# A change to a kernel

A Trainium2 kernel in Tile for eight cores. Each change is traced through the code before it is run; then its result is given, and at the end why.

## The inputs

From the reference program:

~~~python
D_MODEL = 1024
BATCH = 1
SEQ = 2048
DEPTH = 1
PLE_DIM = 256
RWKV_HEADS = 8
RWKV_HEAD_DIM = 64
RWKV_WIDTH = RWKV_HEADS * RWKV_HEAD_DIM
DECAY_LORA = 64
AAA_LORA = 64
MV_LORA = 32
GATE_LORA = 128
LNX_EPS = 64e-5
SWA_Q_HEADS = 8
SWA_KV_HEADS = 2
SWA_HEAD_DIM = 64
SWA_GROUP = SWA_Q_HEADS // SWA_KV_HEADS
SWA_WIDTH = SWA_Q_HEADS * SWA_HEAD_DIM
SWA_KV_WIDTH = SWA_KV_HEADS * SWA_HEAD_DIM
WINDOW = 128
BLOCK = 128
ATTN_SCALE = 1.0 / math.sqrt(SWA_HEAD_DIM)
REL_BUCKETS = 32
REL_MAX_DIST = 128
MIX_WIDTH = RWKV_WIDTH + SWA_WIDTH
D_FF = 4 * D_MODEL
NORM_EPS = 1e-6
RWKV_COLS = 3 * RWKV_WIDTH + DECAY_LORA + AAA_LORA + GATE_LORA
SWA_COLS = SWA_WIDTH + 2 * SWA_KV_WIDTH
IN_COLS = RWKV_COLS + SWA_COLS
kernel_name = "hymba_rwkv7_swa_sink_hybrid"
_drawn_inputs = setup_float32
def setup_float32(seed: int = 0) -> dict:
    key = jax.random.key(0)
    ks = iter(jax.random.split(key, 40))
    f32 = jnp.float32
    def nrm(shape, scale):
        return jax.random.normal(next(ks), shape, f32) * scale
    def gain(shape):
        return 1.0 + nrm(shape, 0.05)
    L, Lm1 = DEPTH, DEPTH - 1
    return {
        "x": nrm((BATCH, SEQ, D_MODEL), 1.0),
        "p": nrm((DEPTH, BATCH, SEQ, PLE_DIM), 1.0),
        "norm_mix_g": gain((L, D_MODEL)),
        "w_in": nrm((L, D_MODEL, IN_COLS), D_MODEL ** -0.5),
        "mu_shift": jax.random.uniform(next(ks), (L, RWKV_COLS), f32),
        "w0": jax.random.uniform(next(ks), (L, RWKV_WIDTH), f32, -5.0, 0.0),
        "w_up": nrm((L, DECAY_LORA, RWKV_WIDTH), 0.1),
        "a0": nrm((L, RWKV_WIDTH), 0.1),
        "a_up": nrm((L, AAA_LORA, RWKV_WIDTH), 0.5 * AAA_LORA ** -0.5),
        "g_up": nrm((L, GATE_LORA, RWKV_WIDTH), GATE_LORA ** -0.5),
        "vres_down": nrm((Lm1, D_MODEL, MV_LORA), D_MODEL ** -0.5),
        "mu_vres": jax.random.uniform(next(ks), (Lm1, MV_LORA), f32),
        "v0": 1.0 + nrm((Lm1, RWKV_WIDTH), 0.1),
        "vres_up": nrm((Lm1, MV_LORA, RWKV_WIDTH), 0.5 * MV_LORA ** -0.5),
        "k_k": 0.85 + nrm((L, RWKV_WIDTH), 0.05),
        "k_a": 1.0 + nrm((L, RWKV_WIDTH), 0.05),
        "r_k": nrm((L, RWKV_HEADS, RWKV_HEAD_DIM), 0.1),
        "lnx_g": gain((L, RWKV_WIDTH)),
        "lnx_b": nrm((L, RWKV_WIDTH), 0.01),
        "sinks": nrm((L, SWA_Q_HEADS), 1.0),
        "rel_bias": nrm((REL_BUCKETS, SWA_Q_HEADS), 0.5),
        "w_out": nrm((L, MIX_WIDTH, D_MODEL), MIX_WIDTH ** -0.5),
        "norm_mlp_g": gain((L, D_MODEL)),
        "w_ff_up": nrm((L, D_MODEL, D_FF), D_MODEL ** -0.5),
        "w_ff_down": nrm((L, D_FF, D_MODEL), D_FF ** -0.5),
        "ple_proj": nrm((L, PLE_DIM, D_MODEL), PLE_DIM ** -0.5),
        "ple_norm_g": gain((L, D_MODEL)),
        "ple_gate": nrm((L, D_MODEL, D_MODEL), D_MODEL ** -0.5),
        "final_norm_g": gain((D_MODEL,)),
    }
def setup_float32(seed=0):
    import zlib
    import numpy as np
    out = dict(_drawn_inputs(seed))
    spreads = {}
    factors = {'w_up': 3.183,
     'a0': 3.799,
     'k_k': 14.715,
     'k_a': 2.73,
     'lnx_g': 3.455,
     'lnx_b': 30.276,
     'sinks': 8.0,
     'ple_norm_g': 3.36,
     'rel_bias': 3.228}
    for name, (base, spread) in spreads.items():
        noise = np.random.default_rng([zlib.crc32(name.encode()), seed]).standard_normal(out[name].shape)
        drawn = base * np.exp(spread * noise) if base else spread * noise
        out[name] = __import__('jax').numpy.asarray(drawn.astype(out[name].dtype))
    for name, factor in factors.items():
        out[name] = (out[name] * factor).astype(out[name].dtype)
    return out
def setup_inputs():
    return {k: jnp.asarray(v).astype(jnp.bfloat16) for k, v in setup_float32(0).items()}
~~~

## The kernel

This version passes the check below. Parts that the changes do not touch are left out, as marked.

~~~python
import math
from contextlib import ExitStack
import ml_dtypes
import numpy as np
import concourse.bass as bass
from concourse import mybir
from concourse.libnrt import PhysicalAddress, get_dma_mask_from_physical, logical_to_physical_core_id
F32 = mybir.dt.float32
BF = mybir.dt.bfloat16
ACT = mybir.ActivationFunctionType
OP = mybir.AluOpType
AX = mybir.AxisListType
GROUPS = [list(range(8))]
DBG = None
NEG = -1.0e30
NEWTON = 2
def input_shard_spec():
    return {}
def _constants():
    i = np.arange(128)
    same64 = (i[:, None] // 64) == (i[None, :] // 64)
    same16 = (i[:, None] // 16) == (i[None, :] // 16)
# ... lines 23 to 30 left out
    scan = np.tile((np.arange(256) % 64 != 0) * 1.0, (128, 1))
# ... lines 32 to 45 left out
    return big.astype(ml_dtypes.bfloat16), hot2.astype(ml_dtypes.bfloat16), flag
def _route(arm):
    node = arm.node_id_4 & 1
    first = arm.logical - arm.logical % 8
    phys = [logical_to_physical_core_id(first + r, node, trn_type="TRN2") for r in range(8)]
    masks = [get_dma_mask_from_physical(p, phys[0]) for p in phys]
    me = arm.logical % 8
    assert phys[me] == arm.pa.phys
    return me, phys[0], masks[me], sum(bin(m).count("1") for m in masks)
def kernel(tc, ins, outs):
    nc = tc.nc
# ... lines 57 to 60 left out
    wd = nc.dram_tensor("relvec", [8, 768], BF, kind="Internal")
    pid = nc.sync.partition_id()
    V, S, G, PE = nc.vector, nc.scalar, nc.gpsimd, nc.tensor
    def dbg(name, ap):
        if DBG is not None:
            d = nc.dram_tensor("dbg_" + name, list(ap.shape), ap.dtype, kind="Internal")
            nc.sync.dma_start(out=d[tuple(slice(None) for _ in ap.shape)], in_=ap)
            DBG.append("dbg_" + name)
    with (
        tc.sbuf_pool(name="keep", bufs=1) as kp,
        tc.sbuf_pool(name="wA", bufs=5) as wp,
        tc.psum_pool(name="ps", bufs=1) as pp,
        ExitStack() as xpx,
    ):
        pools = {}
        def bank(name="b", dt=F32, tag=None):
            tag, bufs = pools[tag or pools["tag"]]
            return pools["pool"].tile([128, 512] if dt == F32 else [128, 1024], dt, name=name, tag=tag, bufs=bufs)
        def use(tag):
            pools["tag"] = tag
# ... lines 81 to 87 left out
        xin = kp.tile([128, 2, 1024], BF, name="xin")
        W = rp.tile([128, 2, 4, 4, 128], BF, name="W")
        BK = rp.tile([128, 4, 4, 2, 64], BF, name="BK")
        AR = rp.tile([128, 4, 4, 2, 64], BF, name="AR")
        xh = W[:, 0, 0:2].rearrange("p a c t -> p (a c t)")
        xd = ins["x"][0]
        cb = kp.tile([128, 1280], BF, name="cb")
        ident, center, ones = cb[:, 0:128], cb[:, 128:256], cb[:, 256:384]
        mmk, ndk, adk, aok, scanm, flip = cb[:, 384:512], cb[:, 512:640], cb[:, 640:768], cb[:, 768:896], cb[:, 896:1152], cb[:, 1152:1280]
        flag = kp.tile([128, 10], F32, name="flag")
        pr = kp.tile([58, 128], BF, name="pr")
# ... lines 99 to 104 left out
        def row(eng, nm):
            src = ins[nm][0]
            if nm == "r_k":
                src = src.rearrange("h d -> (h d)")
            n = dict(rows)[nm]
            eng.dma_start(out=pr[off[nm] : off[nm] + n, :], in_=src.rearrange("(b p) -> b p", p=128))
        wtiles = [wp.tile([128, 8, 512], BF, name=f"win{i}", tag="w8k") for i in range(5)]
# ... lines 112 to 114 left out
        def load_win(gi):
            c = order[gi]
            t = wtiles[gi // 2][:, :, (gi % 2) * 256 : (gi % 2) * 256 + 256]
            nc.sync.dma_start(out=t, in_=win_d[:, :, c : c + 256])
            for half in range(2):
                wcol[c + 128 * half] = t[:, :, half * 128 : half * 128 + 128]
        lw = rp.tile([128, 2, 512], BF, name="lw")
        V.memset(lw[:], 0.0)
        gup = rp.tile([128, 512], BF, name="gup")
        hot = rp.tile([33, 768], BF, name="hot")
        rb = rp.tile([33, 8], BF, name="rb")
        snk = rp.tile([128, 8], BF, name="snk")
        pin = rp.tile([128, 2, 256], BF, name="pin")
        gple = rp.tile([128, 1024], BF, name="gple")
        gfin = kp.tile([128, 1024], BF, name="gfin")
        wple = rp.tile([128, 2, 1024], BF, name="wple")
        V.memset(rb[:], NEG)
        for t in range(2):
            nc.sync.dma_start(out=xin[:, t], in_=xd[bass.ds(pid * 256 + t * 128, 128), :])
        nc.sync.dma_start(out=xh, in_=xd[bass.ds((pid * 256 + 1920) % 2048, 128), :])
        S.dma_start(out=cb[:], in_=big_d[:, :])
        row(S, "norm_mix_g")
        row(S, "mu_shift")
        row(S, "w0")
        nc.sync.dma_start(out=flag[:], in_=flag_d[bass.ds(pid, 1), :].to_broadcast([128, 10]))
        row(G, "a0")
        row(G, "k_k")
# ... lines 142 to 144 left out
        load_win(1)
        row(nc.sync, "lnx_g")
        row(nc.sync, "lnx_b")
        row(nc.sync, "norm_mlp_g")
        load_win(2)
        nc.sync.dma_start(out=lw[0:64, 0], in_=ins["w_up"][0])
        nc.sync.dma_start(out=lw[64:128, 1], in_=ins["a_up"][0])
        nc.sync.dma_start(out=gup[:], in_=ins["g_up"][0])
        load_win(3)
        for gi in range(4, 10):
            load_win(gi)
        nc.sync.dma_start(out=hot[:], in_=hot_d[:, :])
        nc.sync.dma_start(out=rb[0:32, :], in_=ins["rel_bias"][:, :])
        nc.sync.dma_start(out=snk[:], in_=ins["sinks"][0:1, :].to_broadcast([128, 8]))
        nc.sync.dma_start(out=pin[:], in_=ins["p"][0, 0][bass.ds(pid * 256, 256), :].rearrange("(t p) f -> p t f", p=128))
        nc.sync.dma_start(out=wple[:], in_=ins["ple_proj"][0].rearrange("(k p) f -> p k f", p=128))
        nc.sync.dma_start(out=gple[:], in_=ins["ple_norm_g"][0:1, :].to_broadcast([128, 1024]))
        nc.sync.dma_start(out=gfin[:], in_=ins["final_norm_g"][:].unsqueeze(0).to_broadcast([128, 1024]))
        def stream(pool, tag, src, rows_, i, bufs):
            t = pool.tile([128, 8, 512] if not rows_ else [128, 4, 1024], BF, name="wst", tag=tag, bufs=bufs)
            nc.sync.dma_start(out=t[:], in_=src[:, i * 4 : i * 4 + 4, :] if rows_ else src[:, :, i * 512 : i * 512 + 512])
            return t[:]
        wout_d = ins["w_out"][0].rearrange("(k p) f -> p k f", p=128)
# ... lines 168 to 172 left out
        prm = kp.tile([128, 58], F32, name="prm")
# ... lines 174 to 176 left out
        nhalf = kp.tile([128, 8], F32, name="nhalf")
        V.memset(nhalf[:], -0.5)
        I32 = mybir.dt.int32
        def rstd(out, in_, eps, scale=1.0):
            n = out.free_size() if hasattr(out, "free_size") else int(np.prod(out.shape[1:]))
            nw = kp.tile([128, 3, 16], F32, name="nw", bufs=3)
# ... lines 183 to 194 left out
        def rstdp(out, in_, eps):
            G.tensor_scalar(out=out, in0=in_, scalar1=eps, scalar2=None, op0=OP.add)
            G.tensor_tensor(out=out, in0=out, in1=nhalf[:, 0 : out.shape[1]], op=OP.pow)
        def par(nm, i):
            return prm[:, off[nm] + i : off[nm] + i + 1]
        prx = kp.tile([128, 40], F32, name="prx")
# ... lines 201 to 207 left out
        rkm = rp.tile([128, 4, 128], BF, name="rkm")
        for j in range(4):
            V.tensor_scalar(out=rkm[:, j], in0=ones, scalar1=par("r_k", j), scalar2=None, op0=OP.mult)
        if True:
            ss = kp.tile([128, 3], F32, name="ss")
            rs = kp.tile([128, 3], F32, name="rs")
            junk = BK[:, 0:2].rearrange("p a c b t -> p (a c b t)")
            dg = sp.tile([128, 3, 128], BF, name="dg")
# ... lines 216 to 227 left out
            hT = rp.tile([128, 8, 384], BF, name="hT")
# ... lines 229 to 236 left out
            def proj(blk, out):
                b = bank("zb")
                w = wcol[blk * 128]
                for k in range(8):
                    PE.matmul(b[:, 0:257], lhsT=w[:, k], rhs=hT[:, k, 127:384], start=(k == 0), stop=(k == 7))
                m = sp.tile([128, 256], BF, name="zm", bufs=2)
                S.mul(out=m[:], in_=b[:, 0:256], mul=par("mu_shift", blk))
                V.scalar_tensor_tensor(out=out, in0=b[:, 1:257], scalar=prx[:, blk : blk + 1], in1=m[:], op0=OP.mult, op1=OP.add)
            xwa = rp.tile([128, 256], BF, name="xwa")
            xg = rp.tile([128, 256], BF, name="xg")
# ... lines 247 to 251 left out
            vT = rp.tile([128, 4, 256], BF, name="vT")
            Pend = rp.tile([128, 4, 4], F32, name="Pend")
            E = rp.tile([128, 4, 256], BF, name="E")
            Fb = rp.tile([128, 4, 256], BF, name="Fb")
            GT = rp.tile([128, 4, 4, 64], BF, name="GT")
            BKT = rp.tile([128, 4, 4, 128], BF, name="BKT")
            UV = rp.tile([128, 2, 4, 4, 64], BF, name="UV")
            Rf = rp.tile([128, 4, 4, 64], BF, name="Rf")
            idp = rp.tile([128, 4, 4, 64], BF, name="idp")
            Rg = rp.tile([128, 4, 256], BF, name="Rg")
            Z = rp.tile([128, 5, 4, 128], BF, name="Z")
            XK = rp.tile([128, 4, 4, 128], BF, name="XK")
            zero = rp.tile([128, 512], BF, name="zero")
# ... lines 265 to 268 left out
            idr = rp.tile([128, 4, 64], BF, name="idr")
            for h in range(2):
                q = slice(h * 64, h * 64 + 64)
                G.tensor_copy(out=idr[q], in_=ident[q, q].unsqueeze(1).to_broadcast([64, 4, 64]))
                G.tensor_copy(out=Z[q, 0, :, 64:128], in_=idr[q])
            NDt = [sp.tile([128, 4, 128], BF, name=f"ND{c}") for c in range(4)]
            ABt = [sp.tile([128, 4, 128], BF, name=f"AB{c}") for c in range(4)]
            PPt = [sp.tile([128, 256], BF, name=f"PP{c}") for c in range(2)]
# ... lines 277 to 281 left out
            def ch(ap):
                return ap.rearrange("p (c t) -> p c t", c=4)
            def m4(out, lhsT, rhs, start=True, stop=True):
                for c in range(4):
                    PE.matmul(out[:, c * 128 : c * 128 + 128], lhsT=lhsT[:, c], rhs=rhs[:, c], start=start, stop=stop, skip_group_check=True)
            def v4(b):
                return b[:].rearrange("p (j t) -> p j t", j=4)
            cnt = [0]
            def evict(out, in_):
                cnt[0] += 1
                if cnt[0] % 2:
                    V.tensor_copy(out=out, in_=in_)
                else:
                    S.copy(out=out, in_=in_)
            tags = dict(AD="t1", A4="t1", ET="t1", N2="t3", X0="t3", X3="t3", A2="t4", X1="t4", AO="t6", X2="t6")
            D4t = [sp.tile([128, 4, 128], BF, name=f"D4{c}") for c in range(4)]
            for c in range(4):
                G.memset(D4t[c][:], 0.0)
            def sol(name):
                return sp.tile([128, 4, 128], BF, name=name, tag=tags[name], bufs=4)
# ... lines 302 to 316 left out
            def cstep(j, name, lhsT, rhs, add=None, block=None):
# ... lines 318 to 324 left out
                t = None if block is not None else sp.tile([128, 4, 64], BF, name=name, tag="c" + name, bufs=4)[:]
                for q in half if block is not None else [slice(0, 128)]:
                    dst = block[q, :, q] if block is not None else t
                    if j % 2:
# ... lines 329 to 333 left out
                return t if block is None else block[:]
            half = [slice(0, 64), slice(64, 128)]
            def prep_a(j):
                def tt(name, dt=BF):
                    return sp.tile([128, 256], dt, name=name, bufs=2)
# ... lines 339 to 360 left out
                rf = sp.tile([128, 4], F32, name="rnf", bufs=2)
                rnb = sp.tile([128, 4], BF, name="rnb", bufs=2)
# ... lines 363 to 366 left out
                rn2 = sp.tile([128, 4, 64], BF, name="rn2", bufs=2)
# ... lines 368 to 394 left out
            def front(j):
                ND, AB = NDt[j], ABt[j]
# ... lines 397 to 401 left out
                bkp = sp.tile([128, 4, 128], BF, name="bkp", bufs=2)
# ... lines 403 to 409 left out
                D1 = sp.tile([128, 4, 64], BF, name="D1", bufs=4)
# ... lines 411 to 427 left out
                AD, AO = sol("AD")[:], sol("AO")[:]
# ... lines 429 to 431 left out
            def x0(j, m):
                bx = bank("x0_b", tag=("sol", "prep")[j % 2])
                for c in range(4):
                    for h in range(2):
                        q = half[h]
                        PE.matmul(bx[q, c * 128 : c * 128 + 64], lhsT=AR[:, j, c, 0, :], rhs=ident[:, q], start=True, stop=True, skip_group_check=True)
                        PE.matmul(bx[q, c * 128 + 64 : c * 128 + 128], lhsT=W[:, h, j, c, 0:64], rhs=UV[:, h, j, c, :], start=True, stop=True, skip_group_check=True)
                m["X0"] = sol("X0")[:]
                (S.copy if j % 2 else V.tensor_copy)(out=m["X0"], in_=v4(bx))
# ... lines 441 to 471 left out
            wv8 = rp.tile([8, 768], BF, name="wv8")
# ... lines 473 to 477 left out
            biasN = rp.tile([128, 8, 256], BF, name="biasN")
            biasT = rp.tile([128, 2, 8, 128], BF, name="biasT")
# ... lines 480 to 482 left out
            biasP = rp.tile([128, 8, 128], BF, name="biasP")
# ... lines 484 to 507 left out
            qT = rp.tile([128, 4, 256], BF, name="qT")
# ... lines 509 to 514 left out
            kTT = rp.tile([128, 2, 384], BF, name="kTT")
# ... lines 516 to 522 left out
            va = rp.tile([128, 3, 2, 66], BF, name="va")
# ... lines 524 to 531 left out
            LZ = xp.tile([128, 4, 4, 64], BF, name="LZ")
            snd = xp.tile([128, 4, 128], BF, name="snd")
            allz = xp.tile([128, 8, 4, 128], BF, name="allz")
            nmx = rp.tile([128, 2, 2, 4], BF, name="nmx")
            nsk = rp.tile([128, 2, 4], BF, name="nsk")
            esk = rp.tile([128, 2, 2, 4], F32, name="esk")
            swT = kp.tile([128, 4, 256], BF, name="swT")
            Sp = xp.tile([128, 8, 4, 64], BF, name="Sp")
            S0 = xp.tile([128, 4, 64], BF, name="S0")
            V.tensor_scalar(out=nsk[:], in0=snk[:].rearrange("p (j h) -> p h j", h=2), scalar1=-1.0, scalar2=None, op0=OP.mult)
            def local_states():
                for c2 in range(2):
                    b = bank("lz_b", tag="sol")
                    for i in range(2):
                        for j in range(4):
                            for h in range(2):
                                q = half[h]
                                col = i * 256 + j * 64
                                PE.matmul(b[q, col : col + 64], lhsT=BKT[:, j, c2 * 2 + i, q], rhs=UV[:, h, j, c2 * 2 + i, :], start=True, stop=True, skip_group_check=True)
                    evict(LZ[:, c2 * 2 : c2 * 2 + 2], b[:].rearrange("p (c j t) -> p c j t", c=2, j=4))
# ... lines 552 to 568 left out
            def logits(tb, jj):
                bs = [bank("lg_b", tag="swa") for h in range(2)]
                for h in range(2):
                    hs = slice(h + 4 * jj, h + 4 * jj + 3, 2)
                    b3 = bs[h][:].rearrange("p (j t) -> p j t", j=2)
                    if tb == 0:
# ... lines 575 to 590 left out
            def probs(tb, kb):
                if kb == 0:
                    PTs[tb] = rp.tile([128, 2, 2, 512], BF, name="PT", bufs=2)
                PT = PTs[tb]
# ... lines 595 to 607 left out
            def pv(tb):
                PT = PTs[tb]
                so = sos[tb] = xp.tile([128, 4, 2, 64], BF, name="so", bufs=2)
                for h in range(2):
# ... lines 612 to 616 left out
                    den = xp.tile([128, 4], F32, name="den", bufs=2)
# ... lines 618 to 620 left out
            def swt(tb):
                b = bank("swt_b", BF, tag="swa")
                for j in range(4):
                    PE.transpose(b[:, j * 128 : j * 128 + 128], sos[tb][:, j].rearrange("p h d -> p (h d)"), ident)
                S.copy(out=swT[:, :, tb * 128 : tb * 128 + 128], in_=b[:, 0:512].rearrange("p (j t) -> p j t", j=4))
            Y = []
            def local_outputs():
                Y.extend([bank("yE", tag="prep"), bank("yO", tag="prep")])
                for h in range(2):
                    PE.matmul(Y[h][:], lhsT=zero[:, 0:128], rhs=zero[:], start=True, stop=False, skip_group_check=True)
                for c in range(4):
                    t0 = (c % 2) * 64
                    for h in range(2):
                        for j in range(4):
                            col = (c // 2) * 256 + j * 64
                            PE.matmul(Y[h][t0 : t0 + 64, col : col + 64], lhsT=W[:, h, j, c, 64:128], rhs=UV[:, h, j, c, :], start=False, stop=False, skip_group_check=True)
            def state_outputs(c):
                t0 = (c % 2) * 64
                for j in range(4):
                    for h in range(2):
                        q = half[h]
                        col = (c // 2) * 256 + j * 64
                        PE.matmul(Y[h][t0 : t0 + 64, col : col + 64], lhsT=Rf[q, j, c, :], rhs=Z[q, c, j, 0:64], start=False, stop=False, skip_group_check=True)
            def carry_queries(c):
                b = bank("rg_b", tag="swa")
                b2 = bank("rg_b", tag="swa")
                bq = [b, b2]
                for j in range(4):
                    for h in range(2):
                        q = half[h]
                        PE.matmul(bq[h][q, j * 64 : j * 64 + 64], lhsT=Z[q, c, j, 64:128], rhs=Rf[q, j, c, :], start=True, stop=True)
                for h in range(2):
                    q = half[h]
                    (S.copy if h else V.tensor_copy)(out=Rg[q, :, c * 64 : c * 64 + 64], in_=bq[h][q, 0:256].rearrange("p (j t) -> p j t", j=4))
# ... lines 655 to 665 left out
                    q = half[h]
                    (S.copy if h else V.tensor_copy)(out=Sp[q, r + 1], in_=bp[h][q, 0:256].rearrange("p (j t) -> p j t", j=4))
                if r == 1:
                    V.tensor_scalar(out=S0[:], in0=allz[:, 0, :, 0:64], scalar1=flag[:, 3:4], scalar2=None, op0=OP.mult)
                V.scalar_tensor_tensor(out=S0[:], in0=Sp[:, r + 1], scalar=flag[:, 3 + r : 4 + r], in1=S0[:], op0=OP.mult, op1=OP.add)
            def carried_outputs():
                for tb in range(2):
                    for j in range(4):
                        for h in range(2):
                            q = half[h]
                            col = tb * 256 + j * 64
                            if tb:
                                PE.matmul(Y[h][:, col : col + 64], lhsT=Rg[q, j, 128:256], rhs=S0[q, j, :], start=False, stop=True, skip_group_check=True)
                            else:
                                PE.matmul(Y[h][0:64, col : col + 64], lhsT=Rf[q, j, 0, :], rhs=S0[q, j, :], start=False, stop=True, skip_group_check=True)
                                PE.matmul(Y[h][64:128, col : col + 64], lhsT=Rg[q, j, 64:128], rhs=S0[q, j, :], start=False, stop=True, skip_group_check=True)
            yT = kp.tile([128, 4, 256], BF, name="yT")
            yhs = {}
            def norm():
                sqy = xp.tile([128, 2, 8, 64], F32, name="sqy")
                vs = xp.tile([128, 2, 2, 4], F32, name="vs")
                for h in range(2):
                    S.activation(out=sqy[:, h], in_=Y[h][:].rearrange("p (j t) -> p j t", j=8), func=ACT.Square, scale=0.125)
                for h in range(2):
                    V.tensor_reduce(out=vs[:, h].rearrange("p a j -> p (a j)"), in_=sqy[:, h], axis=AX.X, op=OP.add)
                vsf = vs[:].rearrange("p h a j -> p (h a j)")
                rstd(vsf, vsf, 64e-5)
                for tb in range(2):
                    yhs[tb] = xp.tile([128, 4, 2, 64], BF, name="yh", bufs=2)
                    for h in range(2):
                        y3 = Y[h][:, tb * 256 : tb * 256 + 256].rearrange("p (j t) -> p j t", j=4)
                        V.tensor_mul(out=yhs[tb][:, :, h, :], in0=y3, in1=vs[:, h, tb].unsqueeze(2).to_broadcast([128, 4, 64]))
            def gate(tb):
                b = bank("yt_b", BF, tag="prep")
                for j in range(4):
                    PE.transpose(b[:, j * 128 : j * 128 + 128], yhs[tb][:, j].rearrange("p h d -> p (h d)"), ident)
                tsl = slice(tb * 128, tb * 128 + 128)
                V.tensor_mul(out=yT[:, :, tsl], in0=b[:, 0:512].rearrange("p (j t) -> p j t", j=4), in1=E[:, :, tsl])
                V.tensor_add(out=yT[:, :, tsl], in0=yT[:, :, tsl], in1=Fb[:, :, tsl])
            x1 = xp.tile([128, 2, 1024], F32, name="x1")
            uT = xp.tile([128, 8, 256], BF, name="uT")
            sc = xp.tile([128, 8], F32, name="sc")
            jk = xp.tile([128, 1024], BF, name="jk")
            ep = kp.tile([128, 2, 1024], BF, name="ep")
            def embed(tb):
                b = bank("pT_b", BF, tag="prep")
                for k in range(2):
                    PE.transpose(b[:, k * 128 : k * 128 + 128], pin[:, tb, k * 128 : k * 128 + 128], ident)
                pT = xp.tile([128, 2, 128], BF, name="pT", bufs=2)
                V.tensor_copy(out=pT[:], in_=b[:, 0:256].rearrange("p (k t) -> p k t", k=2))
                es = xp.tile([128, 2], F32, name="es", bufs=2)
                bs = []
                for n in range(2):
                    b = bank("e_b", tag="prep")
                    for k in range(2):
                        PE.matmul(b[:], lhsT=pT[:, k], rhs=wple[:, k, n * 512 : n * 512 + 512], start=(k == 0), stop=(k == 1))
                    S.activation(out=jk[:, 0:512], in_=b[:], func=ACT.Square, scale=1.0 / 32.0, accum_out=es[:, n : n + 1])
                    bs.append(b)
                G.tensor_add(out=es[:, 0:1], in0=es[:, 0:1], in1=es[:, 1:2])
                rstdp(es[:, 0:1], es[:, 0:1], 1e-6)
                G.tensor_scalar(out=es[:, 0:1], in0=es[:, 0:1], scalar1=0.5, scalar2=None, op0=OP.mult)
                for n in range(2):
                    V.scalar_tensor_tensor(out=ep[:, tb, n * 512 : n * 512 + 512], in0=bs[n][:], scalar=es[:, 0:1], in1=gple[:, n * 512 : n * 512 + 512], op0=OP.mult, op1=OP.mult)
            ob = {}
            def outproj(part, tb):
                tsl = slice(tb * 128, tb * 128 + 128)
                for n in range(2):
                    if part == 0:
                        ob[tb, n] = bank("o_b", tag=("sol", "swa")[tb])
                    b = ob[tb, n]
                    for k in range(4):
                        src = (yT if part else swT)[:, k, tsl]
                        PE.matmul(b[:], lhsT=src, rhs=wout[n][:, k if part else k + 4], start=(part == 0 and k == 0), stop=(part == 1 and k == 3))
            def residual(tb):
                for n in range(2):
                    nsl = slice(n * 512, n * 512 + 512)
                    V.tensor_add(out=x1[:, tb, nsl], in0=ob[tb, n][:], in1=xin[:, tb, nsl])
                    S.activation(out=jk[:, nsl], in_=x1[:, tb, nsl], func=ACT.Square, scale=1.0 / 32.0, accum_out=sc[:, tb * 2 + n : tb * 2 + n + 1])
                s0 = sc[:, tb * 2 : tb * 2 + 1]
                G.tensor_add(out=s0, in0=s0, in1=sc[:, tb * 2 + 1 : tb * 2 + 2])
                rstdp(s0, s0, 1e-6)
            def normed(tb):
                tsl = slice(tb * 128, tb * 128 + 128)
                s0 = sc[:, tb * 2 : tb * 2 + 1]
                u = xp.tile([128, 1024], BF, name="u", bufs=2)
                V.tensor_scalar(out=u[:, 0:512], in0=x1[:, tb, 0:512], scalar1=s0, scalar2=None, op0=OP.mult)
                S.mul(out=u[:, 512:1024], in_=x1[:, tb, 512:1024], mul=s0)
                b = bank("ut_b", BF, tag=("sol", "prep")[tb])
                for k in range(8):
                    PE.transpose(b[:, k * 128 : k * 128 + 128], u[:, k * 128 : k * 128 + 128], ident)
                gm = prm[:, off["norm_mlp_g"] : off["norm_mlp_g"] + 8]
                V.tensor_mul(out=uT[:, 0:4, tsl], in0=b[:, 0:512].rearrange("p (k t) -> p k t", k=4), in1=gm[:, 0:4].unsqueeze(2).to_broadcast([128, 4, 128]))
                for k in range(4, 8):
                    S.mul(out=uT[:, k, tsl], in_=b[:, k * 128 : k * 128 + 128], mul=gm[:, k : k + 1])
            with tc.manual_schedule(engines={mybir.EngineType.PE}):
                local_states()
                chain(0)
                logits(0, 0)
                chain(1)
                logits(0, 1)
                chain(2)
                logits(1, 0)
                chain(3)
                with tc.collective(replica_groups=GROUPS, shared_outs=[allz[:]], sems=1) as cc:
                    (recv,) = cc.sems
                    inc = cc.remote_dma_broadcast_einops(allz[:].rearrange("p r j t -> p r (j t)"), snd[:].rearrange("p j t -> p (j t)"), remote_sem=recv, repeat="R p f -> S p R f")
                    cc.wait_inc(recv, inc, acquire=[allz[:]])
                logits(1, 1)
                local_outputs()
                probs(0, 0)
                probs(0, 1)
                prefix(1)
                state_outputs(1)
                prefix(2)
                state_outputs(2)
                prefix(3)
                state_outputs(3)
                prefix(4)
                carry_queries(1)
                prefix(5)
                carry_queries(2)
                prefix(6)
                carry_queries(3)
                carried_outputs()
                norm()
                pv(0)
                probs(1, 0)
                swt(0)
                probs(1, 1)
                outproj(0, 0)
                pv(1)
                gate(0)
                gate(1)
                swt(1)
                outproj(1, 0)
                residual(0)
                outproj(0, 1)
                outproj(1, 1)
                residual(1)
                embed(0)
                normed(0)
                normed(1)
                embed(1)
        dbg("yT", yT[:])
        dbg("swT", swT[:])
        dbg("ep", ep[:])
        dbg("x1", x1[:])
        rwx.close()
        with tc.sbuf_pool(name="ff", bufs=1, reuse_waits="tile") as fp:
            wup += [stream(fp, "wB", wup_d, False, i, 5) for i in range(3, 8)]
            wdn = [stream(fp, "wB", wdn_d, True, i, 5) for i in range(2)]
            wdn += [stream(wp, "w8k", wdn_d, True, i, 5) for i in range(2, 7)]
            wdn += [stream(fp, "wB", wdn_d, True, 7, 5)]
            wgate = [stream(fp, "wB", wg_d, False, i, 5) for i in range(2)]
            hid = fp.tile([128, 32, 256], BF, name="hid")
            for f2 in range(16):
                b = bank("up_b", tag=("sol", "swa")[f2 % 2])
                for i in range(2):
                    f = f2 * 2 + i
                    for k in range(8):
                        PE.matmul(b[:, i * 256 : i * 256 + 256], lhsT=wup[f // 4][:, k, (f % 4) * 128 : (f % 4) * 128 + 128], rhs=uT[:, k], start=(k == 0), stop=(k == 7), skip_group_check=True)
                r = fp.tile([128, 512], BF, name="relu", bufs=3)
                S.activation(out=r[:], in_=b[:], func=ACT.Relu)
                V.tensor_mul(out=hid[:, f2 * 2 : f2 * 2 + 2].rearrange("p a t -> p (a t)"), in0=r[:], in1=r[:])
            outd = outs[0][0].rearrange("(r t p) f -> t p r f", r=8, p=128)
            def down(tb, n):
                a = bank("dn_b", tag="prep")
                for f in range(32):
                    PE.matmul(a[:], lhsT=hid[:, f, tb * 128 : tb * 128 + 128], rhs=wdn[f // 4][:, f % 4, n * 512 : n * 512 + 512], start=(f == 0), stop=(f == 31))
                return a
            def tail(tb, accs):
                x2 = fp.tile([128, 1024], F32, name="x2")
                x2b = fp.tile([128, 1024], BF, name="x2b")
                x2T = fp.tile([128, 8, 128], BF, name="x2T")
                for n in range(2):
                    nsl = slice(n * 512, n * 512 + 512)
                    V.tensor_add(out=x2b[:, nsl], in0=accs[n][:], in1=x1[:, tb, nsl])
                    b = bank("x2t_b", BF, tag="sol")
                    for k in range(4):
                        PE.transpose(b[:, k * 128 : k * 128 + 128], x2b[:, n * 512 + k * 128 : n * 512 + k * 128 + 128], ident)
                    S.copy(out=x2T[:, n * 4 : n * 4 + 4], in_=b[:, 0:512].rearrange("p (k t) -> p k t", k=4))
                    V.tensor_add(out=x2[:, nsl], in0=accs[n][:], in1=x1[:, tb, nsl])
                gt = fp.tile([128, 1024], BF, name="gt")
                xg3 = fp.tile([128, 1024], BF, name="xg3")
                fin = fp.tile([128, 1024], BF, name="fin", bufs=2)
                s0 = sc[:, 4 + tb * 2 : 5 + tb * 2]
                s1 = sc[:, 5 + tb * 2 : 6 + tb * 2]
                for n in range(2):
                    nsl = slice(n * 512, n * 512 + 512)
                    b = bank("gate_b", tag="swa")
                    for k in range(8):
                        PE.matmul(b[:], lhsT=x2T[:, k], rhs=wgate[n][:, k], start=(k == 0), stop=(k == 7))
                    S.activation(out=gt[:, nsl], in_=b[:], func=ACT.Tanh, scale=0.5)
                    V.scalar_tensor_tensor(out=gt[:, nsl], in0=gt[:, nsl], scalar=1.0, in1=ep[:, tb, nsl], op0=OP.add, op1=OP.mult)
                    V.tensor_add(out=x2[:, nsl], in0=x2[:, nsl], in1=gt[:, nsl])
                    S.activation(out=jk[:, nsl], in_=x2[:, nsl], func=ACT.Square, scale=1.0 / 32.0, accum_out=s1 if n else s0)
                    V.tensor_mul(out=xg3[:, nsl], in0=x2[:, nsl], in1=gfin[:, nsl])
                G.tensor_add(out=s0, in0=s0, in1=s1)
                rstdp(s0, s0, 1e-6)
                V.tensor_scalar(out=fin[:], in0=xg3[:], scalar1=s0, scalar2=None, op0=OP.mult)
                for arm in tc.SwitchCoreId([mybir.EngineType.Pool], n=512):
                    me, root, mask, total = _route(arm)
                    cc.remote_dma(every[tb][:, me], fin[:], remote_sem=cc.sems[tb], pid=PhysicalAddress.from_phys(root).pnc, routing_id=arm.pa.rid, dma_engine_mask=mask)
                    if me == 0:
                        cc.wait_inc(cc.sems[tb], total, acquire=[every[tb][:]])
                with tc.If(pid == 0):
                    nc.sync.dma_start(out=outd[tb], in_=every[tb][:])
            every = [fp.tile([128, 8, 1024], BF, name=f"every{tb}") for tb in range(2)]
            with tc.collective(replica_groups=GROUPS, shared_outs=[every[0][:], every[1][:]], sems=2) as cc:
                a0 = [down(0, n) for n in range(2)]
                tail(0, a0)
                a1 = [down(1, n) for n in range(2)]
                tail(1, a1)
~~~

## The check

Each version is built for the chip and then run in the instruction-level simulator with its race detector on. The run must end, and the outputs must be finite and agree with the reference within bounds. A version can fail by a data race, a semaphore race, a deadlock, NaN or inf, wrong values, a read of memory that it has not written, or a refusal by the build. The simulator fills memory that was never written with NaN and refuses most reads of bytes that still belong to an earlier tile. Tile gives a tile its slot at its first write; tiles of one tag take their slots in the order in which the code first writes them, while other ready work may be reordered; a deadlock over slots is found when the kernel is built.

## Change 1, to the kernel above

~~~diff
--- before.py
+++ after.py
@@ -863,15 +863,21 @@
                 G.tensor_add(out=s0, in0=s0, in1=s1)
                 rstdp(s0, s0, 1e-6)
                 V.tensor_scalar(out=fin[:], in0=xg3[:], scalar1=s0, scalar2=None, op0=OP.mult)
+                n = (2, 4)[tb]
+                sems = cc.sems[0:2] if tb == 0 else cc.sems[2:6]
+                csl = [slice(i * 1024 // n, (i + 1) * 1024 // n) for i in range(n)]
                 for arm in tc.SwitchCoreId([mybir.EngineType.Pool], n=512):
                     me, root, mask, total = _route(arm)
-                    cc.remote_dma(every[tb][:, me], fin[:], remote_sem=cc.sems[tb], pid=PhysicalAddress.from_phys(root).pnc, routing_id=arm.pa.rid, dma_engine_mask=mask)
+                    for i in range(n):
+                        cc.remote_dma(every[tb][:, me, csl[i]], fin[:, csl[i]], remote_sem=sems[i], pid=PhysicalAddress.from_phys(root).pnc, routing_id=arm.pa.rid, dma_engine_mask=mask)
                     if me == 0:
-                        cc.wait_inc(cc.sems[tb], total, acquire=[every[tb][:]])
+                        for i in range(n):
+                            cc.wait_inc(sems[i], total, acquire=[every[tb][:, :, csl[i]]])
                 with tc.If(pid == 0):
-                    nc.sync.dma_start(out=outd[tb], in_=every[tb][:])
+                    for i in range(n):
+                        nc.sync.dma_start(out=outd[tb][:, :, csl[i]], in_=every[tb][:, :, csl[i]])
             every = [fp.tile([128, 8, 1024], BF, name=f"every{tb}") for tb in range(2)]
-            with tc.collective(replica_groups=GROUPS, shared_outs=[every[0][:], every[1][:]], sems=2) as cc:
+            with tc.collective(replica_groups=GROUPS, shared_outs=[every[0][:], every[1][:]], sems=6) as cc:
                 a0 = [down(0, n) for n in range(2)]
                 tail(0, a0)
                 a1 = [down(1, n) for n in range(2)]
~~~

### Trace

1. The diff, hunk by hunk.
 - `n = (2, 4)[tb]`: rebinds the local `n` of `tail`; `tb` is 0 or 1.
 - `sems = ...`: takes a slice of `cc.sems`, entries 0 and 1 for `tb` 0, entries 2 to 5 for `tb` 1.
 - `csl = [...]`: column slices of the 1024 columns.
 - Inside the Pool arms: one `cc.remote_dma` becomes `n` of them, each from columns of `fin` to the same columns of `every[tb][:, me]`, each on its own semaphore.
 - `wait_inc`: one wait becomes `n`, each acquiring `every[tb][:, :, csl[i]]`.
 - Inside `tc.If(pid == 0)`: one store becomes `n` stores, on the SP queue.
 - `sems=2` becomes `sems=6` on the collective.
 No PSUM bank, pool tag or tile shape changes.

2. The rebinding of `n`. Earlier in `tail`, `for n in range(2)` occurs twice: in the `x2b` loop and in the `gate_b` loop. Both have ended before `n = (2, 4)[tb]`, and after it no statement wants the old value. Does `tc.SwitchCoreId([mybir.EngineType.Pool], n=512)` take the local? No, that `n` is a keyword name with the literal 512. The list comprehension reads `n` as it is built, so it sees 2 or 4. In `a0 = [down(0, n) for n in range(2)]` the `n` belongs to the comprehension, outside `tail`. `i` is not used elsewhere in `tail`. Nothing here leaks.

3. Slices by hand. `tb` 0, `n` 2: i=0 gives 0 to 512, i=1 gives 512 to 1024. `tb` 1, `n` 4: i=0 gives 0 to 256, i=1 256 to 512, i=2 512 to 768, i=3 768 to 1024. `i * 1024 // n` is evaluated left to right, so 3*1024//4 = 768. The union is all 1024 columns, with no column twice and none left out. Pieces are 1024 bytes per partition for `tb` 0 and 512 bytes for `tb` 1.

4. Semaphore indices. `tail(0, a0)` uses `cc.sems[0:2]`, two entries, indexed 0 and 1. `tail(1, a1)` uses `cc.sems[2:6]`, four entries, indexed 0 to 3. The largest absolute index is 5, and `sems=6` provides 0 to 5. Is `cc.sems` a sequence that can be sliced? The kernel unpacks it in `(recv,) = cc.sems` and indexes it in the removed line `cc.sems[tb]`, the uses of a list or tuple; its type is not printed, so a small doubt remains. Six semaphores are few against the 256 on the core, of which some are reserved.

5. Increments against waits. In each arm, `_route` gives `masks[me]` and `total`, the sum of set bits over eight masks. A core's piece i is one `remote_dma` with `dma_engine_mask=mask`, which adds one per engine of that mask; this is the accounting by which the unchanged formula `total` served one DMA per sender. Now semaphore `sems[i]` receives one DMA from each of eight cores, so it ends at the same `total`. Does a narrower piece use fewer engines? The source `fin[:, csl[i]]` and the destination `every[tb][:, me, csl[i]]` both keep 128 partitions as dim 0, and only the contiguous run shrinks, from 2048 to 1024 or 512 bytes. The Trainium skill derives the engine count of a copy from the slowest dim, which is still 128. The count of a masked remote copy is not spelled out further, but nothing that it would depend on by that rule has changed.

6. Could one wait be met by other increments? The trouble with two DMAs in flight on one semaphore is that early engines of the later one fill the count. Here piece 0 and piece 1 from the same sender go to different semaphores, and `tb` 1 uses a disjoint set from `tb` 0. Each semaphore therefore takes exactly eight DMAs in the whole collective and is awaited once, for their whole sum. With sender masks whose bits sum to `total`, the wait is met only after every engine of every sender has posted. If a single semaphore had been kept for all pieces, a wait for `total` could have passed early; the added semaphores prevent that.

7. Order of the Pool stream. On the core with `me == 0` the trips are: remote DMA 0, ..., remote DMA n-1, then wait 0, ..., wait n-1. All its own sends are issued before it waits. The other seven cores only send. No sender waits inside the arm for anything that core 0 does after its own sends, so there is no cycle here. For `tb` 1, core 0's Pool must first pass the waits of `tb` 0. Those depend on the other cores' `tail(0)`, which do not wait for core 0's `tail(1)`. The waits therefore end, in any order of arrival.

8. Reads of `fin`. `V.tensor_scalar(out=fin[:], ...)` writes all 1024 columns before the sends, and each of the n DMAs reads a part of them. `fin` has `bufs=2` and is made once per `tail`, so `tb` 1 gets the other slot and does not overwrite bytes that a `tb` 0 piece is still reading. Every read has its writer.

9. Reads of `every[tb]` on core 0. Piece i is read by `nc.sync.dma_start(out=outd[tb][:, :, csl[i]], in_=every[tb][:, :, csl[i]])`. Its bytes come from eight senders, ranks 0 to 7, in the same columns, and `cc.wait_inc(sems[i], total, acquire=[every[tb][:, :, csl[i]]])` covers exactly that region: 128 by 8 by 512 or 256. Tile tracks the read after the acquire and puts the SP wait on Pool. Could store 0 read while piece 1 is still landing? The bytes are disjoint: columns 0 to 512 of each row against 512 to 1024. A coarser tracker would only delay a store. Is a part of a shared output accepted as an acquire? The collective declares `shared_outs=[every[0][:], every[1][:]]`, and earlier acquires named whole tiles. The argument is an access pattern and the parts lie within the declared tile; a rule demanding equality is not visible, so this is the point least covered by printed lines.

10. Remote writes before the receiver is ready. `every` and its declaration in the collective are unchanged, and the pieces write the same total bytes after the same collective entry. Splitting moves no write ahead of that entry.

11. Stores. `outd` is `(r t p) f -> t p r f` with r=8 and p=128, so t=2, and `outd[tb]` is 128 by 8 by 1024. Slicing the last dim gives 128 by 8 by 512 or 256, equal to the source shape. Each run is contiguous, 1024 or 512 bytes: 1024 runs over 16 engines is 64 per engine, far below 65,535. The 512-byte run meets the line-rate minimum, so no small-write path is entered. The n stores of a `tb` write disjoint parts of `outd[tb]`, and together all of it.

12. Legality and code size. A Pool-issued SBUF-to-SBUF remote DMA with unit inner step has the kind of operand it had, with 128 partitions in dim 0. Core 0's arm grows from one send and one wait to four and four at most; others grow to four sends. Arms of unequal length already existed through `if me == 0`. SBUF use is unchanged, as no tile is added.

13. Weighing. No step found a fault. The riskiest new access is core 0's partial store of `every[tb]`; it is closed by the separate `sems[i]` with its full `total` and by an acquire over the same `csl[i]`. Doubt is left on slicing `cc.sems`, on partial acquires, and on the engine count of a narrower masked send. The forecast is that the version passes.

Verdict before the run: it passes the check (chance of passing: 86 in 100).

### Result

The version passed the check.

## Why change 1 passed

A near version read memory that it had not written, or went out of bounds:

~~~text
concourse.bass_interp.WorkerFailure: Worker process crashed during simulation: 1 (exit code 1)
Worker 1 raised RuntimeError: Attempt to read data for sbuf tensor every0_2601 (id: 273) accessed memory that's potentially conflicting with
- Z_289 (line 262, id: 54)
- XK_290 (line 263, id: 55)
- zero_291 (line 264, id: 56)
- idr_295 (line 269, 
~~~

From that version to this one:

~~~diff
--- before.py
+++ after.py
@@ -864,13 +864,19 @@
                 rstdp(s0, s0, 1e-6)
                 V.tensor_scalar(out=fin[:], in0=xg3[:], scalar1=s0, scalar2=None, op0=OP.mult)
+                n = (2, 4)[tb]
+                sems = cc.sems[0:2] if tb == 0 else cc.sems[2:6]
+                csl = [slice(i * 1024 // n, (i + 1) * 1024 // n) for i in range(n)]
                 for arm in tc.SwitchCoreId([mybir.EngineType.Pool], n=512):
                     me, root, mask, total = _route(arm)
-                    cc.remote_dma(every[tb][:, me, 0:64], fin[:, 0:64], remote_sem=cc.sems[tb], pid=PhysicalAddress.from_phys(root).pnc, routing_id=arm.pa.rid, dma_engine_mask=mask)
+                    for i in range(n):
+                        cc.remote_dma(every[tb][:, me, csl[i]], fin[:, csl[i]], remote_sem=sems[i], pid=PhysicalAddress.from_phys(root).pnc, routing_id=arm.pa.rid, dma_engine_mask=mask)
                     if me == 0:
-                        cc.wait_inc(cc.sems[tb], total, acquire=[every[tb][:]])
+                        for i in range(n):
+                            cc.wait_inc(sems[i], total, acquire=[every[tb][:, :, csl[i]]])
                 with tc.If(pid == 0):
-                    nc.sync.dma_start(out=outd[tb], in_=every[tb][:])
+                    for i in range(n):
+                        nc.sync.dma_start(out=outd[tb][:, :, csl[i]], in_=every[tb][:, :, csl[i]])
             every = [fp.tile([128, 8, 1024], BF, name=f"every{tb}") for tb in range(2)]
-            with tc.collective(replica_groups=GROUPS, shared_outs=[every[0][:], every[1][:]], sems=2) as cc:
+            with tc.collective(replica_groups=GROUPS, shared_outs=[every[0][:], every[1][:]], sems=6) as cc:
                 a0 = [down(0, n) for n in range(2)]
                 tail(0, a0)
~~~

The place most easily broken is coverage on core 0. The stores `in_=every[tb][:, :, csl[i]]` read every column, so every column must be sent and its arrival must be counted before the read.

`csl` runs 0:512 and 512:1024 for `tb` 0, and four runs of 256 for `tb` 1. The send `every[tb][:, me, csl[i]], fin[:, csl[i]]` uses the same slices from all eight cores, so the union is all 1024 columns. `cc.wait_inc(sems[i], total, acquire=[every[tb][:, :, csl[i]]])` ties each store to the count of its own piece. `cc.wait_inc` only declares the count and holds no engine; core 0's later reads of the acquired bytes wait for it. Each of the six semaphores takes one send per core.

The near version sent only `every[tb][:, me, 0:64], fin[:, 0:64]` while `nc.sync.dma_start(out=outd[tb], in_=every[tb][:])` read all 1024 columns. Its count was still met, because `total` counts mask bits and not bytes. Columns 64 to 1023 were never written, so the simulator refused the read of `every0_2601`, naming earlier tiles such as `XK_290` and `zero_291` as potentially conflicting.

On a chip. No chip run of this version is shown, and a pass in the simulator leaves that open.

The trace in hindsight. Steps 3, 5 and 9 decided it: full column cover, one `total` per semaphore, and an acquire over the same slice as the store.

Step 7 is false where it says "core 0's Pool must first pass the waits of `tb` 0": `wait_inc` executes nothing by default, so Pool is not held. Its finding of no cycle stands. Step 9 is false in "puts the SP wait on Pool": it is core 0's later read, the store, that waits for the count.

The pass settles the doubts on slicing `cc.sems`, on acquiring part of a shared output, and on the increments of a narrower masked send. For that last point step 5 leaned on the unchanged 128 partitions of dim 0.

To carry over. When a remote gather is split into column pieces, check that the pieces sent cover every column that is later read, and, where each piece is awaited on its own, that it has its own semaphore and an acquire that covers its slice. A met count does not show that all the bytes were sent.
